# A change to a kernel

A Trainium2 kernel in raw Bass. Each change is traced through the code before it is run; then its result is given, and at the end why.

## The inputs

From the reference program:

~~~python
D_MODEL = 2048
BATCH = 1
SEQ = 512
DEPTH = 1
DEC_BATCH = 8
DEC_SEQ = 8
PAST_LEN = 4096
PAGE_SIZE = 128
D_MIX = D_MODEL
HEAD_DIM = 128
A_WIDTH = D_MIX // 2
A_HEADS = A_WIDTH // HEAD_DIM
B_WIDTH = D_MIX - A_WIDTH
B_GROUPS = B_WIDTH // HEAD_DIM
CHUNK = 128
CONV_W = 3
D_FF = ((8 * D_MODEL) // 3 + 255) // 256 * 256
IN_COLS = 2 * A_WIDTH + 3 * B_WIDTH
EPS = 1e-6
kernel_name = "hybrid_chunk_sgu_shortconv_convffn_step"
_drawn_inputs = setup_inputs
def setup_inputs(seed: int = 0) -> dict:
    key = jax.random.key(seed)
    ks = jax.random.split(key, 24)
    f32 = jnp.float32
    nrm = lambda k, s, sc=1.0: (jax.random.normal(k, s, f32) * sc)
    gain = lambda k, s: 1.0 + 0.1 * jax.random.normal(k, s, f32)
    return {
        "x_prompt": nrm(ks[0], (BATCH, SEQ, D_MODEL)),
        "x_sample": nrm(ks[1], (DEC_BATCH, DEC_SEQ, D_MODEL)),
        "state_conv_mix": nrm(ks[2], (DEPTH, DEC_BATCH, CONV_W - 1, B_WIDTH)),
        "state_conv_ffn": nrm(ks[3], (DEPTH, DEC_BATCH, CONV_W - 1, D_FF)),
        "norm_mix_g": gain(ks[4], (DEPTH, D_MODEL)),
        "w_in": nrm(ks[5], (DEPTH, D_MODEL, IN_COLS), D_MODEL ** -0.5),
        "sgu_norm_g": gain(ks[6], (DEPTH, A_WIDTH)),
        "w_s": nrm(ks[7], (DEPTH, A_HEADS, CHUNK, CHUNK), CHUNK ** -0.5),
        "b_s": gain(ks[8], (DEPTH, A_HEADS, CHUNK)),
        "conv_mix_w": nrm(ks[9], (DEPTH, CONV_W, B_WIDTH), CONV_W ** -0.5),
        "conv_mix_b": nrm(ks[10], (DEPTH, B_WIDTH), 0.01),
        "out_norm_a_g": gain(ks[11], (DEPTH, A_WIDTH)),
        "out_norm_b_g": gain(ks[12], (DEPTH, B_WIDTH)),
        "w_out": nrm(ks[13], (DEPTH, D_MIX, D_MODEL), D_MIX ** -0.5),
        "norm_ffn_g": gain(ks[14], (DEPTH, D_MODEL)),
        "w_gate": nrm(ks[15], (DEPTH, D_MODEL, D_FF), D_MODEL ** -0.5),
        "w_up": nrm(ks[16], (DEPTH, D_MODEL, D_FF), D_MODEL ** -0.5),
        "conv_ffn_w": nrm(ks[17], (DEPTH, CONV_W, D_FF), CONV_W ** -0.5),
        "conv_ffn_b": nrm(ks[18], (DEPTH, D_FF), 0.01),
        "w_down": nrm(ks[19], (DEPTH, D_FF, D_MODEL), D_FF ** -0.5),
        "final_norm_g": gain(ks[20], (D_MODEL,)),
    }
def setup_inputs(seed=0):
    import zlib
    import numpy as np
    out = dict(_drawn_inputs(seed))
    spreads = {}
    factors = {'conv_mix_b': 8.0, 'conv_ffn_b': 8.0}
    for name, (base, spread) in spreads.items():
        noise = np.random.default_rng([zlib.crc32(name.encode()), seed]).standard_normal(out[name].shape)
        drawn = base * np.exp(spread * noise) if base else spread * noise
        out[name] = __import__('jax').numpy.asarray(drawn.astype(out[name].dtype))
    for name, factor in factors.items():
        out[name] = (out[name] * factor).astype(out[name].dtype)
    return out
~~~

## The kernel

This version passes the check below. Parts that the changes do not touch are left out, as marked.

~~~python
from contextlib import ExitStack
import concourse.bass as bass
from concourse import mybir
F32 = mybir.dt.float32
F32R = mybir.dt.float32r
ALU = mybir.AluOpType
ACT = mybir.ActivationFunctionType
ds = bass.ds
P = 128
def build_layer(nc, x_prompt, x_sample, state_conv_mix, state_conv_ffn, norm_mix_g, w_in, sgu_norm_g,
                w_s, b_s, conv_mix_w, conv_mix_b, out_norm_a_g, out_norm_b_g, w_out, norm_ffn_g,
                w_gate, w_up, conv_ffn_w, conv_ffn_b, w_down, final_norm_g,
# ... lines 13 to 16 left out
    FF = w_gate.shape[2]
# ... lines 18 to 21 left out
    HALF = T // 2
# ... lines 23 to 25 left out
    FT = FF // P
    PK = KT // 2
    PJ = KT // 2
    STD = 4
    PAIRS = FT // 2
    VISITS = KT // 2
    CHUNKS = ((0, 3), (3, 3), (6, 4), (10, 4), (14, 4), (18, 4))
    LAST_V = VISITS * (len(CHUNKS) - 1)
    X2_CHUNK = 2
    JM = 4
# ... lines 36 to 39 left out
    NQ = 7
    N_LAST = N0 + NQ * (FT - STD - 1)
    D0 = N0 + NQ * (FT - STD)
# ... lines 43 to 47 left out
    with ctx:
# ... lines 49 to 56 left out
        def sb(name, shape, dt=F32, at=None):
            n = 4
            for s in shape[1:]:
                n *= s
            n = -(-n // 32) * 32
            off = place[0] if at is None else at
            if at is None:
                place[0] += n
                assert place[0] <= base + ARENA, (name, place[0] - base)
            return nc.alloc_sbuf_tensor_at(name, shape, dt, offset=off)
# ... lines 67 to 69 left out
        h_at = place[0]
# ... lines 71 to 92 left out
        FORM = 2 * PJ * HALF * 4
# ... lines 94 to 96 left out
        raw = sb("raw", [P, 2, PK, P])
# ... lines 98 to 128 left out
        rows_end = place[0] + ROWS * FT * 4
# ... lines 130 to 135 left out
        hq = sb("hq", [P, 4, 2, PJ, HALF], F32R, at=h_at)
        tq = sb("tq", [P, 2, 2, PJ, HALF], F32R, at=n_at)
        raw_c = sb("raw_c", [P, PK, P], at=h_at + 2 * FORM)
        raw_d = sb("raw_d", [P, PK, P], at=h_at + 2 * FORM + 4096)
        raw_e = sb("raw_e", [P, PK, P], at=h_at + 2 * FORM + 8192)
        snap = sb("snap", [P, HALF], at=h_at + 2 * FORM + 17280)
        stage_b = sb("stage_b", [P, 2, 2, HALF], F32R, at=h_at + 2 * FORM + 12288)
        SLOT = JM * 2 * HALF * 4
        slots = [sb(f"form{n}", [P, JM, 2, HALF], F32R, at=h_at + n * SLOT) for n in (0, 1, 2, 3, 9, 10, 8, 7, 6, 4, 5, 11)]
        down0 = sb("down0", [P, JM, 2, 2, P], at=raw_at)
        down1 = sb("down1", [P, JM, 2, 2, P], at=w_hi_at + 8192)
        down_v0 = sb("down_v0", [P, 3, 2, 2, P], at=h_at + 2 * FORM + 8192)
        dw_hi = sb("dw_hi", [P, 4, JM, P], F32R, at=w_hi_at)
        dw_lo = sb("dw_lo", [P, 4, JM, P], F32R, at=w_lo_at)
        down_s = sb("down_s", [P, 2, JM, P], at=w_lo_at + 8192)
        down_s0 = sb("down_s0", [P, 3, P], at=h_at + 2 * FORM + 14336)
        assert 2 * FORM + 14336 + 3 * P * 4 <= 2 * FORM + 17280 and len(slots) * SLOT == 6 * FORM
        out_nat = sb("out_nat", [P, TB + 1, DM], at=h_at + 4 * SLOT)
# ... lines 154 to 174 left out
        raw_landed = [sem(f"raw_landed{i}") for i in range(2)]
        hi_ready = sem("hi_ready")
        lo_ready = sem("lo_ready")
        piece_done = sem("piece_done")
        down_landed = [sem(f"down_landed{i}") for i in range(2)]
        form_landed = [sem(f"form_landed{i}") for i in range(12)]
        s13_ready = sem("s13_ready")
# ... lines 182 to 186 left out
        bank_read = sem("bank_read")
        b12_read = sem("b12_read")
        c_landed = sem("c_landed")
        d_landed = sem("d_landed")
        sum_done = sem("sum_done")
# ... lines 192 to 288 left out
        act_scratch = nc.dram_tensor("act_scratch", [P, NQ * PAIRS * T], F32).ap()
        act_forms = act_scratch.rearrange("p (t j s) -> p t j s", t=NQ, j=PAIRS)
# ... lines 291 to 295 left out
        def down_sum(v):
            n = visit(v)[1]
            return down_s0[:, 0:n] if v == 0 else down_s[:, v % 2, 0:n]
        def down_form(v, k):
            n = visit(v)[1]
# ... lines 301 to 307 stand in the diff
        def act_round(r):
            return ((ue[:, 0:2, :], slice(0, 2)), (ue[:, 0:5:4, :], slice(2, 5, 2)),
                    (ue[:, 1:3, :], slice(3, 7, 3)), (ue[:, 0:1, :], slice(5, 6)))[r]
        def first_piece(i, u):
            return i * (4 * NQ) + (N0 - 4 * NQ + NQ * u)
        def banks(v):
            if v < LAST_V:
                b = 4 * (v % 2)
                return b, b + 1, b + 2, b + 3
            a, c, d = ((0, 2, 3), (2, 3, 0), (3, 0, 2))[(v - LAST_V) % 3]
# ... lines 318 to 320 left out
        def _(sp):
            def load(q, c, src, first=False):
                if not first:
                    sp.wait_ge(lo_ready, q - 1)
# ... lines 325 to 327 left out
                sp.dma_start(dst, src).then_inc(raw_landed[c % 2], 16)
# ... lines 329 to 335 left out
            sp.dma_start(vec_nat[0:KT, :], norm_mix_g[0].rearrange("(t c) -> t c", c=P)).then_inc(gain_landed, 16)
            for tb in range(TB + 1):
                if tb < TB:
                    sp.dma_start(x_nat[tb][:, :], xp[tb * P:(tb + 1) * P, :]).then_inc(xnat_landed[tb], 16)
                else:
                    sp.dma_start(x_nat[tb][0:SAMP, :], xs).then_inc(xnat_landed[tb], 16)
# ... lines 342 to 361 left out
            def quad_loads(i, u, first=False):
                n, f = first_piece(i, u), i * 4 + u
                def part(w, e, dst, landed):
                    sp.dma_start(dst, wpart(w, f, e)).then_inc(landed, 16)
                if first:
                    sp.wait_ge(lo_ready, n - 1)
                    part(w_gate, 0, raw[:, 0], raw_landed[0])
                    sp.wait_ge(b12_read, 1)
                    part(w_up, 0, raw_c[:, :, :], c_landed)
                    part(w_up, 1, raw_d[:, :, :], d_landed)
                    sp.wait_ge(lo_ready, n)
# ... lines 373 to 385 stand in the diff
                for u in range(4):
                    quad_loads(i, u)
            for v in range(VISITS * len(CHUNKS)):
                f0, n, g = visit(v)
                if v == 0:
                    sp.wait_ge(stage_b_out, 16 * (PAIRS - 2))
                    sp.wait_ge(sum_done, 4 * (FT - STD))
                sp.wait_ge(lo_ready, N_LAST + 5 if v < 2 else D0 + NQ * (v - 1))
                sp.dma_start(down_buf(v)[:, 0:n].rearrange("p j e n c -> p (j e) (n c)"),
                             w_down[0][2 * f0 * P:2 * (f0 + n) * P, g * 2 * P:(g + 1) * 2 * P].rearrange(
                                 "(k p) c -> p k c", p=P)).then_inc(down_landed[v % 2], 16)
            for n, tb in enumerate((1, 3)):
                sp.wait_ge(out_a, n + 1)
                sp.dma_start(y_prompt[0][tb * P:(tb + 1) * P, :], out_nat[:, tb, :]).then_inc(stored_sp, 16)
            sp.wait_ge(rows_out, 5 * 16)
            sp.wait_ge(v_out[0], 16 * HEADS // 2)
            sp.wait_ge(v_out[1], 16 * HEADS // 2)
            sp.wait_ge(stored_sp, 2 * 16)
            sp.wait_ge(stored, 3 * 16)
        @block.gpsimd
        def _(pool):
# ... lines 407 to 552 left out
            def load_form(k, *free):
                f0, n = CHUNKS[k // NQ]
                pool.wait_ge(*free)
                g.dma_start(slots[k % 12][:, 0:n].bitcast(F32).rearrange("p j s t -> p (j s t)"),
                            act_forms[:, k % NQ, f0:f0 + n, :].rearrange("p j s -> p (j s)")
                            ).then_inc(form_landed[k % 12], 16)
            def add_x2(n, v):
                pool.wait_ge(bank_read, 4 * v + 4)
                g.dma_start(X[:, 2 * n:2 * n + 2, :].rearrange("p k t -> p (k t)"),
                            x2_scratch[:, 2 * n * T:(2 * n + 2) * T], accum_op=ALU.add).then_inc(x_back[n], 16)
            def sums13(v):
                pool.wait_ge(down_landed[v % 2], 16 * (v // 2 + 1))
                if v == 1:
                    pool.wait_ge(piece_done, D0)
                g.tensor_tensor(down_sum(v), down_form(v, 6), down_form(v, 5), ALU.add).then_inc(s13_ready, 1)
                g.tensor_tensor(down_form(v, 6), down_form(v, 0), down_form(v, 6), ALU.subtract).then_inc(s13_ready, 1)
            def snap_add(v, n, ready, j, half):
                pool.wait_ge(ready, v + 1)
                xt = X[:, j, half * HALF:(half + 1) * HALF]
                g.tensor_tensor(xt, xt, snaps[:, n, :], ALU.add).then_inc(snap_added, 1)
            def fin_sum(j):
                pool.wait_ge(fsq_ready, j + 1)
                pool.wait_ge(facc_done, j + 1)
                g.tensor_tensor(facc[:, :], facc[:, :], fin_sq[j % 2][:, :], ALU.add).then_inc(facc_done, 1)
            pool.wait_ge(act_stored, 16 * 10)
            pool.wait_ge(stage_b_out, 16 * 2)
            for k, n in ((0, 1), (1, 1), (2, 3), (3, 3), (4, 2), (5, 4), (6, 2)):
                if k == 2:
                    pool.wait_ge(down_landed[0], 16)
                load_form(k, piece_done, N_LAST + n)
            store_act(PAIRS - 1, 0)
            sums13(0)
            rows_ffn(FT - 1)
            for v in range(VISITS * len(CHUNKS)):
                ch, gv = v // VISITS, v % VISITS
                if v == 1:
                    pool.wait_ge(rows_staged, 1)
                    g.dma_start(new_ffn_prompt[0, 0].rearrange("r (t c) -> (r t) c", c=P), ffn_stage[0:2 * FT, 0, :]).then_inc(rows_out, 16)
                    rows = new_ffn_sample[0].rearrange("b k (t c) -> (b k t) c", c=P)
                    g.dma_start(rows[0:5 * P, :].rearrange("(n p) c -> p n c", p=P), ffn_stage[:, 1:6, :]).then_inc(rows_out, 16)
                    g.dma_start(rows[5 * P:2 * NB * FT, :], ffn_stage[0:2 * NB * FT - 5 * P, 6, :]).then_inc(rows_out, 16)
                    g.dma_start(new_mix_prompt[0, 0].rearrange("r (t c) -> (r t) c", c=P), mix_stage[0:16, 0, :]).then_inc(rows_out, 16)
                    g.dma_start(new_mix_sample[0].rearrange("b k (t c) -> (b k t) c", c=P), mix_stage[:, 1, :]).then_inc(rows_out, 16)
                if v == 2:
                    pool.wait_ge(rows_out, 5 * 16)
                    g.memset(facc[:, :], 0.0).then_inc(facc_done, 1)
                if ch == X2_CHUNK + 1:
                    pool.wait_ge(x_back[gv], 16)
                if v >= VISITS:
                    pool.wait_ge(bank_read, 4 * (v - VISITS) + 4)
                    snap_add(v, 0, p1_snap, 2 * gv, 0)
                if v > LAST_V:
# ... lines 605 to 607 left out
                if v + 1 < VISITS * len(CHUNKS):
                    sums13(v + 1)
# ... lines 610 to 639 left out
        def _(act):
# ... lines 641 to 818 left out
            def act_hi(j, r, first=False):
# ... lines 820 to 832 left out
                else:
                    last = isinstance(j, int) and j == PAIRS - 1
                    act.wait_ge(act_stored, j * 48 + 16 * (r + 1 - (r == 3 and not last)))
                a.activation(st[:, :, 0, :], act_round(r)[0], ACT.Copy).then_inc(acthi_ready, 1)
            def a_landed(i, u):
                return i * 64 + (u * 16 + 16 * (G0 // 2 + 2 * STD + 1) - 64)
            def cd_landed(i, u):
                return i * 64 + (u * 16 + 16 - 64)
            def sums(i, u, k):
                return i * 16 + (u * 4 + k - 16)
            def form_hi(i, u, t):
# ... lines 844 to 857 stand in the diff
                    js = slice(4 * h, 4 * h + 4)
                    act.wait_ge(t_sub, subs - 1 + h)
                    a.activation(dst(js), x(js), ACT.Copy).then_inc(t_hi, 1)
            def std_quad(q):
# ... lines 862 to 866 left out
                else:
                    if q == STD - 1:
# ... lines 869 to 898 left out
                elif q == 2:
                    act.wait_ge(t_lo, 6)
                    t_form_hi(lambda js: xqr(js, 0, 1), lambda js: xq(js, 1, 0), 8)
            for q in range(STD):
                std_quad(q)
            def quad(i, u, prev=True, last=False):
                q = i * 4 + u
                j = i * 2 + (-1, 0, 0, 1)[u]
                n = first_piece(i, u)
                b = 4 * (u % 2)
                nxt = (i, u + 1) if u < 3 else (i + 1, 0)
# ... lines 910 to 922 stand in the diff
                a.activation(up_sum[:, HALF:T], ps[:, b + 1, 0:HALF], ACT.Copy).then_inc(s5_done, 1)
# ... lines 924 to 927 left out
                act.wait_ge(c11_done, q - (STD - 1))
                a.activation(snap[:, :], ps[:, b, 0:HALF], ACT.Copy).then_inc(s2_done, 1)
                tap2_ffn(q)
                if last:
# ... lines 932 to 959 left out
            def bank_snap(v, n, k, bank, done):
                act.wait_ge(piece_done, D0 + NQ * v + k + 1)
                if v > VISITS:
                    act.wait_ge(snap_added, 3 * (v - 1 - VISITS) + n + 1)
                elif v >= 1:
                    act.wait_ge(bank_read, 4 * (v - 1) + (1, 4, 2)[n])
                a.activation(snaps[:, n, :], ps[:, bank, 0:HALF], ACT.Copy).then_inc(done, 1)
            def last_tile(j, read):
                act.wait_ge(bank_read, read)
# ... lines 969 to 977 left out
            for v in range(VISITS * len(CHUNKS)):
                gv, m = v % VISITS, NQ * v
# ... lines 980 to 985 left out
                if v > LAST_V:
                    last_tile(2 * gv - 1, 4 * v)
                down_hi(m + 5)
                down_hi(m + 6)
                bank_snap(v, 2, 3, bank_a, u2_snap)
                if v == 0:
                    rows_stage()
                elif v in (2, 4, 6):
                    act_hi(PAIRS - 1, v // 2)
                more = v + 1 < VISITS * len(CHUNKS)
                if more:
                    down_hi(m + 7)
                    down_hi(m + 8)
                if v >= LAST_V:
# ... lines 1000 to 1013 left out
        def _(dve):
# ... lines 1015 to 1017 left out
            def split_lo(q, c):
                dve.wait_ge(hi_ready, q + 1)
                v.tensor_tensor(w_lo[:, c % 4], raw[:, c % 2], w_hi[:, c % 4].bitcast(F32),
                                ALU.subtract).then_inc(lo_ready, 1)
# ... lines 1022 to 1032 left out
            def x_lo(u):
# ... lines 1034 to 1037 left out
                v.tensor_tensor(h_lo[at], xg_of(kq, n), h_hi[at].bitcast(F32), ALU.subtract).then_inc(xlo_ready, 1)
# ... lines 1039 to 1269 left out
            def act_lo(j, r):
                st = act_stage(j, r)[0]
                dve.wait_ge(acthi_ready, j * 4 + (r + 1))
                v.tensor_tensor(st[:, :, 1, :], act_round(r)[0], st[:, :, 0, :].bitcast(F32),
                                ALU.subtract).then_inc(act_ready, 1)
            def act_t1(j):
                dve.wait_ge(act_prod, j * 2 + 1)
                v.tensor_tensor(ue[:, 1, :], ue[:, 2, :], ue[:, 0, :], ALU.subtract).then_inc(act_sub, 1)
            def act_t32(j):
                dve.wait_ge(act_prod, j * 2 + 2)
                v.tensor_tensor(ue[:, 2, :], ue[:, 4, :], ue[:, 2, :], ALU.subtract).then_inc(act_sub, 1)
                v.tensor_tensor(ue[:, 1, :], ue[:, 4, :], ue[:, 1, :], ALU.subtract).then_inc(act_sub, 1)
            def act_t4(j):
                dve.wait_ge(act_sub, j * 4 + 3)
                dve.wait_ge(act_ready, j * 4 + 2)
                v.tensor_tensor(ue[:, 0, :], ue[:, 1, :], ue[:, 0, :], ALU.subtract).then_inc(act_sub, 1)
            def t_form(dst, in0, in1, done):
                for h in range(2):
# ... lines 1288 to 1291 left out
                    v.tensor_tensor(dst(js), in0(js), in1(js), ALU.subtract).then_inc(done, 1)
            t_count = [0]
            def form_lo(i, u, t):
                n = first_piece(i, u) + t
                c = (N0 + NQ * u + t) % 4
                dve.wait_ge(hi_ready, n + 1)
                v.tensor_tensor(w_lo[:, c], quad_form(t), w_hi[:, c].bitcast(F32), ALU.subtract).then_inc(lo_ready, 1)
            def cd_landed(i, u):
                return i * 64 + (u * 16 + 16 - 64)
            def sums(i, u, k):
                return i * 16 + (u * 4 + k - 16)
            def sum1(i, u):
                dve.wait_ge(c_landed, cd_landed(i, u))
                dve.wait_ge(d_landed, cd_landed(i, u))
# ... lines 1306 to 1318 stand in the diff
                n = G0 + 4 * q
                if q < STD - 1:
                    split2_lo(n + 4, 0)
                else:
                    form_lo(1, 0, 0)
                    sum1(1, 0)
# ... lines 1325 to 1331 stand in the diff
                    act_lo(0, 2)
                    t_form(lambda js: xqr(js, 1, 1), lambda js: xq(js, 0, 1), lambda js: xqr(js, 0, 0).bitcast(F32), t_lo)
# ... lines 1334 to 1345 left out
                    act_t32(q // 2)
                if q < STD - 1:
# ... lines 1348 to 1353 stand in the diff
                if q == 0:
                    t_form(lambda js: xq(js, 0, 0), lambda js: xq(js, 0, 1), lambda js: xq(js, 0, 0), t_sub)
                    t_form(lambda js: tq[:, 0, 1, js], lambda js: xq(js, 0, 0), lambda js: tq[:, 0, 0, js].bitcast(F32), t_lo)
                    dve.wait_ge(t_lo, 2)
                    t_form(lambda js: xq(js, 0, 0), lambda js: xq(js, 1, 1), lambda js: xq(js, 0, 0), t_sub)
                elif q == 1:
# ... lines 1360 to 1362 left out
                elif q == 2:
                    t_form(lambda js: xqr(js, 1, 0), lambda js: xq(js, 1, 0), lambda js: xqr(js, 0, 1).bitcast(F32), t_lo)
            sum4(1, 0)
            def up2(q, n, b):
                dve.wait_ge(piece_done, n)
                dve.wait_ge(s5_done, q - (STD - 1))
                v.tensor_tensor(up_sum[:, HALF:T], ps[:, b, 0:HALF], up_sum[:, HALF:T], ALU.add)
            def c21(q, b):
                dve.wait_ge(s4_done, q - (STD - 1))
                v.tensor_tensor(up_sum[:, 0:HALF], ps[:, b, 0:HALF], up_sum[:, 0:HALF], ALU.subtract).then_inc(quad_read, 1)
            def times_gate(q, j, odd):
                dve.wait_ge(act_ready, j * 4 + odd)
                to = ue[:, 4 if odd else 2, :]
                dve.wait_ge(quad_read, q - (STD - 1))
# ... lines 1377 to 1381 left out
            def quad(i, u, prev=True, last=False):
                q = i * 4 + u
                n = first_piece(i, u)
                b = 4 * (u % 2)
                nxt = (i, u + 1) if u < 3 else (i + 1, 0)
                j = i * 2 + (-1, 0, 0, 1)[u]
                if prev:
# ... lines 1389 to 1395 stand in the diff
                        act_t1(j)
                    else:
                        act_t32(j)
                form_lo(i, u, 4)
# ... lines 1400 to 1407 stand in the diff
                act_lo(j, 0 if u % 2 else 2)
                dve.wait_ge(piece_done, n + 5)
                dve.wait_ge(s2_done, q - (STD - 1))
                dve.wait_ge(rows_saved, q + HEADS)
                m = SEQ - HALF
                v.tensor_tensor(zpad[:, 2 + HALF:2 + SEQ], ps[:, b + 1, 0:m], snap[:, 0:m], ALU.add)
                v.tensor_tensor(zs[:, :, 2:], samp8(ps[:, b + 1, m:HALF]), samp8(snap[:, m:HALF]),
                                ALU.add).then_inc(z_ready, 1)
                gate_conv(q)
                if last:
                    down_lo(0)
                    down_s2(0)
# ... lines 1420 to 1422 left out
                else:
# ... lines 1424 to 1431 stand in the diff
            def down_lo(m):
                n = visit(m // NQ)[1]
                dve.wait_ge(hi_ready, D0 + m + 1)
                v.tensor_tensor(dw_lo[:, m % 4, 0:n], down_form(m // NQ, m % NQ), dw_hi[:, m % 4, 0:n].bitcast(F32),
                                ALU.subtract).then_inc(lo_ready, 1)
            def down_s2(vi):
                dve.wait_ge(s13_ready, 2 * vi + 2)
                v.tensor_tensor(down_form(vi, 3), down_form(vi, 1), down_form(vi, 0), ALU.subtract).then_inc(s24_ready, 1)
            def down_s4(vi):
                dve.wait_ge(s24_ready, 2 * vi + 1)
                v.tensor_tensor(down_form(vi, 4), down_form(vi, 2), down_form(vi, 3), ALU.subtract).then_inc(s24_ready, 1)
# ... lines 1443 to 1454 left out
            def add_c(vi, j):
                dve.wait_ge(piece_done, D0 + NQ * vi + 3)
# ... lines 1457 to 1460 left out
                v.tensor_tensor(X[:, j, 0:HALF], snaps[:, 0, :] if vi < VISITS else X[:, j, 0:HALF], ps[:, banks(vi)[2], 0:HALF], ALU.add).then_inc(bank_read, 1)
            def add_b(vi, j):
                dve.wait_ge(piece_done, D0 + NQ * vi + 5)
# ... lines 1464 to 1467 left out
                v.tensor_tensor(X[:, j, HALF:T], snaps[:, 2, :] if vi < VISITS else X[:, j, HALF:T], ps[:, banks(vi)[1], 0:HALF], ALU.add).then_inc(bank_read, 1)
            def sub_d(vi, j):
                dve.wait_ge(piece_done, D0 + NQ * vi + 6)
                xt, d = X[:, j + 1, 0:HALF], ps[:, banks(vi)[3], 0:HALF]
                if vi < VISITS:
                    v.tensor_scalar(xt, d, -1.0, None, ALU.mult).then_inc(bank_read, 1)
                else:
                    v.tensor_tensor(xt, xt, d, ALU.subtract).then_inc(bank_read, 1)
# ... lines 1476 to 1528 left out
        def _(pe):
# ... lines 1530 to 1534 left out
            def gemm(q, c, p, q1=None, mid=None, q3=None):
                for half in range(2):
                    cols = slice(half * HALF, (half + 1) * HALF)
                    for s in range(2):
                        if half == 0:
                            pe.wait_ge(lo_ready, q + s + 1)
                        for k in range(PK):
                            kk = s * PK + k
                            last = three(pair(p, half), w_hi[:, (c + s) % 4, k, :], w_lo[:, (c + s) % 4, k, :],
# ... lines 1544 to 1549 left out
            def gemm2_by_k(q, ready, after):
                for kk in range(KT):
                    s, k = kk // PK, kk % PK
                    pe.wait_ge(ready, kk + 1)
                    for tile in range(2):
# ... lines 1555 to 1557 left out
                        for half in range(2):
                            cols = slice(half * HALF, (half + 1) * HALF)
                            last = three(pair(tile, half), w_hi[:, c, k, :], w_lo[:, c, k, :],
# ... lines 1561 to 1571 left out
            def x_transposes(tb):
                n = P if tb < TB else SAMP
                pe.wait_ge(xnat_landed[tb], 16)
                for kq in range(4):
# ... lines 1576 to 1578 left out
                    for k in range(4):
                        last = te.transpose(ps[:, 4 + kq, k * n:(k + 1) * n],
# ... lines 1581 to 1594 left out
            def params_t():
# ... lines 1596 to 1599 left out
                for r in range(4 + 2 * NB):
                    b, c = (6, r) if r < 11 else (7, r - 11)
                    last = te.transpose(ps[:, b, c * FT:(c + 1) * FT], ffn_nat[:, r, :], ident[0:FT, 0:FT])
# ... lines 1603 to 1610 left out
            for half in range(2):
                cols = slice(half * HALF, (half + 1) * HALF)
                pe.wait_ge(xlo_ready, 4 * 3 if half == 0 else 4 * (TB + 1))
                for tile in range(2):
                    if half == 0 and tile == 1:
                        pe.wait_ge(vec_ready, 3)
                    for s in range(2):
# ... lines 1618 to 1620 left out
                        for k in range(PK):
                            kk = s * PK + k
                            last = three(pair(tile, half), w_hi[:, c, k, :], w_lo[:, c, k, :],
# ... lines 1624 to 1654 left out
            def y_ssq(n):
# ... lines 1656 to 1658 left out
                for cols, out in ((slice(0, SEQ), ps[:, SSQ_BANK, :]), (slice(SEQ, T), ssq_samp)):
                    te.matmul(out, ones_r[:, :], sq_hi[:, cols], start=True, stop=False)
                    last = te.matmul(out, ones_r[:, :], sq_lo[:, cols], start=False, stop=True)
# ... lines 1662 to 1672 left out
            def step_u(i, s, q):
                pe.wait_ge(tile_read, i + (HEADS - 1))
                v_transposes(i - 1)
                def sums():
                    pe.wait_ge(v_ready, i)
                    y_ssq(i - 2)
# ... lines 1679 to 1712 left out
            def first_quad():
                for half in range(2):
                    for s in range(2):
                        for k in range(PK):
# ... lines 1717 to 1719 left out
                            for tile in range(2):
                                c = tile + 2 * s
                                if half == 0 and k == 0:
                                    pe.wait_ge(lo_ready, G0 + c + 1)
                                last = three(ps[:, 2 * tile + half, 0:HALF], w_hi[:, c, k, :], w_lo[:, c, k, :],
                                             hq[:, 2 * half + e, 0, j, :], hq[:, 2 * half + e, 1, j, :], kk == 0, kk == KT - 1)
                                if half == 1 and k == PK - 1:
                                    last.then_inc(piece_done, 1)
            def std_quad(q):
# ... lines 1729 to 1732 left out
                for tile, half in ((0, 1), (1, 1), (0, 0), (1, 0)) if q == STD - 1 else ((0, 0), (0, 1), (1, 0), (1, 1)):
                    for s in range(2):
                        c = 2 * tile + s
                        if half == halves[0]:
                            pe.wait_ge(lo_ready, G0 + 4 * q + c + 1)
                        for k in range(PK):
                            kk = s * PK + k
                            e, j = kk % 2, kk // 2
                            last = three(ps[:, b + 2 * tile + half, 0:HALF], w_hi[:, c, k, :], w_lo[:, c, k, :],
                                         hq[:, 2 * half + e, 0, j, :], hq[:, 2 * half + e, 1, j, :], kk == 0, kk == KT - 1)
                        if half == halves[1]:
                            last.then_inc(piece_done, 1)
                        elif q == STD - 1 and tile == 1 and s == 1:
                            last.then_inc(b12_read, 1)
            first_quad()
            pe.wait_ge(rms_ready, KT + 3)
# ... lines 1749 to 1758 stand in the diff
            def product(i, u, t, bank, start, stop):
                n = first_piece(i, u) + t
                c = (N0 + NQ * u + t) % 4
                pe.wait_ge(lo_ready, n + 1)
                for j in range(PJ):
                    out = ps[:, bank, 0:HALF]
                    te.matmul(out, w_hi[:, c, j, :], b_form(t, 0, j), start=start and j == 0, stop=False, skip_group_check=True)
                    te.matmul(out, w_hi[:, c, j, :], b_form(t, 1, j), start=False, stop=False, skip_group_check=True)
                    last = te.matmul(out, w_lo[:, c, j, :], b_form(t, 0, j), start=False, stop=stop and j == PJ - 1,
                                     skip_group_check=True)
                last.then_inc(piece_done, 1)
            def quad(i, u, first=False):
                q = i * 4 + u
                b = 4 * (u % 2)
                if first and u < 2:
# ... lines 1774 to 1784 stand in the diff
                product(i, u, 3, b, False, False)
                pe.wait_ge(s5_done, q - (STD - 1))
                product(i, u, 4, b + 1, False, True)
                if first and u == 0:
                    pe.wait_ge(t_lo, 8)
                product(i, u, 5, b + 3, True, True)
                pe.wait_ge(s2_done, q - (STD - 1))
                product(i, u, 6, b, False, True)
            for u in range(4):
                quad(1, u, first=True)
            with pe.Fori(2, FT // 4) as i:
                for u in range(4):
                    quad(i, u)
            def states_t():
                pe.wait_ge(rows_saved, HEADS + FT)
                pe.wait_ge(act_prod, FT)
                flat = ffn_rows[:, :, :].rearrange("p r t -> p (r t)")
                for n in range(7):
                    at, m = (0, 2 * FT) if n == 0 else (2 * FT + (n - 1) * P, min(P, 2 * NB * FT - (n - 1) * P))
                    te.transpose(ps[0:m, 4 + n // 4, (n % 4) * P:(n % 4 + 1) * P], flat[:, at:at + m], ident[:, :])
                te.transpose(ps[0:16, 6, 0:P], mix_rows[:, 0:2, :].rearrange("p r t -> p (r t)"), ident[:, :])
                te.transpose(ps[:, 6, P:2 * P], mix_rows[:, 2:, :].rearrange("p r t -> p (r t)"),
                             ident[:, :]).then_inc(rows_t, 1)
            def down_product(vi, k, bank, start, stop):
                m = NQ * vi + k
                n = visit(vi)[1]
                form = NQ * (vi // VISITS) + k
                pe.wait_ge(lo_ready, D0 + m + 1)
                if vi % VISITS == 0:
                    pe.wait_ge(form_landed[form % 12], 16 * (form // 12 + 1))
                act_f = slots[form % 12]
                out = ps[:, bank, 0:HALF]
                for j in range(n):
                    te.matmul(out, dw_hi[:, m % 4, j, :], act_f[:, j, 0, :], start=start and j == 0, stop=False, skip_group_check=True)
                    te.matmul(out, dw_hi[:, m % 4, j, :], act_f[:, j, 1, :], start=False, stop=False, skip_group_check=True)
                    last = te.matmul(out, dw_lo[:, m % 4, j, :], act_f[:, j, 0, :], start=False, stop=stop and j == n - 1,
                                     skip_group_check=True)
                last.then_inc(piece_done, 1)
            def out_t(j):
# ... lines 1824 to 1827 left out
                else:
                    pe.wait_ge(bank_read, 4 * LAST_V)
                for b in range(TB):
                    te.transpose(ps[:, 4 + 2 * s, b * P:(b + 1) * P], fin_g[s][:, b * P:(b + 1) * P], ident[:, :])
                te.transpose(ps[0:SAMP, 5 + 2 * s, 0:P], fin_g[s][:, SEQ:T], ident[:, :]).then_inc(f_t, 1)
            for vi in range(VISITS * len(CHUNKS)):
                ba, bb, bc, bd = banks(vi)
                j = 2 * (vi % VISITS)
                if vi == 1:
                    pe.wait_ge(rows_staged, 1)
                elif vi > LAST_V:
                    pe.wait_ge(bank_read, 4 * vi - 3)
                elif vi >= 2:
                    pe.wait_ge(bank_read, 4 * (vi - 1))
                down_product(vi, 0, ba, True, False)
                if vi > LAST_V:
                    pe.wait_ge(bank_read, 4 * vi - 2)
                down_product(vi, 1, bb, True, False)
                if vi > LAST_V:
                    out_t(j - 2)
                    pe.wait_ge(bank_read, 4 * vi - 1)
                down_product(vi, 2, bc, True, True)
                pe.wait_ge(p1_snap, vi + 1)
                down_product(vi, 3, ba, False, False)
                pe.wait_ge(p5_snap, vi + 1)
                down_product(vi, 4, bb, False, True)
                if vi > LAST_V:
                    out_t(j - 1)
                    pe.wait_ge(bank_read, 4 * vi)
                down_product(vi, 5, bd, True, True)
                if vi == 0:
                    states_t()
                pe.wait_ge(u2_snap, vi + 1)
                down_product(vi, 6, ba, False, True)
            out_t(14)
            out_t(15)
            pe.wait_ge(facc_done, KT + 1)
            for tb in range(TB + 1):
                n = P if tb < TB else SAMP
                last = te.matmul(ps[0:n, 0, tb:tb + 1], facc[:, tb * P:tb * P + n], ones[:, 0:1], start=True, stop=True)
            last.then_inc(fssq_done, 1)
_INS = ["x_prompt", "x_sample", "state_conv_mix", "state_conv_ffn", "norm_mix_g", "w_in", "sgu_norm_g", "w_s",
        "b_s", "conv_mix_w", "conv_mix_b", "out_norm_a_g", "out_norm_b_g", "w_out", "norm_ffn_g", "w_gate",
        "w_up", "conv_ffn_w", "conv_ffn_b", "w_down", "final_norm_g"]
# ... lines 1872 to 1889 left out
~~~

## The check

Each version is built for the chip and then run in the instruction-level simulator with its race detector on. The run must end, and the outputs must be finite and agree with the reference within bounds. A version can fail by a data race, a semaphore race, a deadlock, NaN or inf, wrong values, a read of memory that it has not written, or a refusal by the build. The simulator fills memory that was never written with NaN and refuses most reads of bytes that still belong to an earlier tile.

## Change 1, to the kernel above

~~~diff
--- before.py
+++ after.py
@@ -301,7 +301,7 @@
             e, odd = ((0, 0), None, (1, 0), (0, 0), (1, 0), (1, 1), (0, 1))[k] or (0, 0)
             return down_sum(v) if k == 1 else down_buf(v)[:, 0:n, e, odd, :]
         def quad_form(t):
-            return (raw[:, 0], raw_e[:, :, :], raw[:, 1], raw_e[:, :, :], raw[:, 1], raw_d[:, :, :], raw_c[:, :, :])[t]
+            return (raw[:, 1], raw[:, 0], raw_e[:, :, :], raw_e[:, :, :], raw[:, 1], raw_d[:, :, :], raw[:, 0])[t]
         def act_stage(j, r):
             own = r == 2 and not (isinstance(j, int) and j in (0, PAIRS - 1))
             return (stage_b if own else stage)[:, 0:1 if r == 3 else 2], own
@@ -373,13 +373,13 @@
                     part(w_gate, 1, raw[:, 1], raw_landed[1])
                 else:
                     sp.wait_ge(sum_done, i * 16 + (u * 4 - 16))
-                    part(w_gate, 0, raw[:, 0], raw_landed[0])
+                    part(w_up, 0, raw_c[:, :, :], c_landed)
                     sp.wait_ge(lo_ready, n - 2)
                     part(w_gate, 1, raw[:, 1], raw_landed[1])
                     sp.wait_ge(lo_ready, n - 1)
                     part(w_up, 1, raw_d[:, :, :], d_landed)
                     sp.wait_ge(lo_ready, n)
-                    part(w_up, 0, raw_c[:, :, :], c_landed)
+                    part(w_gate, 0, raw[:, 0], raw_landed[0])
             for u in range(4):
                 quad_loads(1, u, first=u == 0)
             with sp.Fori(2, FT // 4) as i:
@@ -844,14 +844,12 @@
                 n = first_piece(i, u) + t
                 c = (N0 + NQ * u + t) % 4
                 act.wait_ge(piece_done, n - 3)
-                if t == 0:
-                    act.wait_ge(raw_landed[0], a_landed(i, u))
-                elif t == 2:
-                    act.wait_ge(raw_landed[1], a_landed(i, u))
+                if t < 2:
+                    act.wait_ge(raw_landed[1 - t], a_landed(i, u))
                 elif t == 5:
                     act.wait_ge(d_landed, cd_landed(i, u))
                 else:
-                    act.wait_ge(sum_done, sums(i, u, {1: 1, 3: 2, 4: 3, 6: 4}[t]))
+                    act.wait_ge(sum_done, sums(i, u, {2: 1, 3: 2, 4: 3, 6: 4}[t]))
                 a.activation(w_hi[:, c], quad_form(t), ACT.Copy).then_inc(hi_ready, 1)
             def t_form_hi(dst, x, subs):
                 for h in range(2):
@@ -910,13 +908,13 @@
                 form_hi(i, u, 3)
                 if prev:
                     silu(q - 1)
-                act.wait_ge(piece_done, n + 1)
+                act.wait_ge(piece_done, n + 2)
                 act.wait_ge(z_ready, q + HEADS)
                 a.activation(snap[:, :], ps[:, b, 0:HALF], ACT.Copy).then_inc(s1_done, 1)
                 form_hi(i, u, 4)
                 if prev and u % 2 == 0:
                     act_hi(j, 1)
-                act.wait_ge(piece_done, n + 2)
+                act.wait_ge(piece_done, n + 3)
                 if u % 2 == 0:
                     act.wait_ge(act_ready, j * 4 + 2)
                 act.wait_ge(act_prod, q)
@@ -1306,13 +1304,13 @@
                 dve.wait_ge(lo_ready, first_piece(i, u))
                 v.tensor_tensor(raw_e[:, :, :], raw_c[:, :, :], raw_d[:, :, :], ALU.add).then_inc(sum_done, 1)
             def sum2(i, u):
-                dve.wait_ge(lo_ready, first_piece(i, u) + 2)
+                dve.wait_ge(lo_ready, first_piece(i, u) + 3)
                 v.tensor_tensor(raw_e[:, :, :], raw_e[:, :, :], raw[:, 0], ALU.subtract).then_inc(sum_done, 1)
             def sum3(i, u):
+                dve.wait_ge(sum_done, sums(i, u, 3))
+                v.tensor_tensor(raw[:, 0], raw[:, 0], raw_c[:, :, :], ALU.subtract).then_inc(sum_done, 1)
+            def sum4(i, u):
                 dve.wait_ge(sum_done, sums(i, u, 2))
-                v.tensor_tensor(raw_c[:, :, :], raw[:, 0], raw_c[:, :, :], ALU.subtract).then_inc(sum_done, 1)
-            def sum4(i, u):
-                dve.wait_ge(lo_ready, first_piece(i, u) + 3)
                 v.tensor_tensor(raw[:, 1], raw[:, 1], raw_e[:, :, :], ALU.subtract).then_inc(sum_done, 1)
             for q in range(STD):
                 b = 4 * (q % 2)
@@ -1325,7 +1323,6 @@
                 gate_conv(q)
                 if q == STD - 1:
                     form_lo(1, 0, 1)
-                    sum2(1, 0)
                 if q == 1:
                     t_form(lambda js: tq[:, 1, 1, js], lambda js: xq(js, 0, 0), lambda js: tq[:, 1, 0, js].bitcast(F32), t_lo)
                 elif q == 2:
@@ -1348,6 +1345,7 @@
                     split2_lo(n + 6, 2)
                 else:
                     form_lo(1, 0, 2)
+                    sum2(1, 0)
                 act_lo(q // 2, q % 2)
                 if q % 2 == 1:
                     act_t4(q // 2)
@@ -1389,7 +1387,6 @@
                     up2(q - 1, n, 4 - b)
                     c21(q - 1, 4 - b)
                 form_lo(i, u, 3)
-                sum3(i, u)
                 if prev:
                     times_gate(q - 1, j, 1 - u % 2)
                     if u % 2:
@@ -1400,8 +1397,9 @@
                 if prev and u % 2 == 0:
                     act_lo(j, 1)
                     act_t4(j)
+                sum3(i, u)
                 form_lo(i, u, 5)
-                dve.wait_ge(piece_done, n + 3)
+                dve.wait_ge(piece_done, n + 2)
                 dve.wait_ge(s1_done, q - (STD - 1))
                 v.tensor_tensor(zpad[:, 2:2 + HALF], ps[:, b + 2, 0:HALF], snap[:, :], ALU.add).then_inc(c11_done, 1)
                 form_lo(i, u, 6)
@@ -1424,8 +1422,8 @@
                     form_lo(*nxt, 0)
                     sum1(*nxt)
                     form_lo(*nxt, 1)
+                    form_lo(*nxt, 2)
                     sum2(*nxt)
-                    form_lo(*nxt, 2)
                     sum4(*nxt)
                 if u % 2 == 0:
                     act_lo(j, 3)
@@ -1749,10 +1747,10 @@
             for q in range(1, STD):
                 std_quad(q)
             def b_form(t, part, j):
-                if t in (0, 2, 4):
-                    return hq[:, (0, 1, 3)[t // 2], part, j, :]
-                if t in (1, 3):
-                    return tq[:, t // 2, part, j, :]
+                if t in (0, 1, 4):
+                    return hq[:, {0: 1, 1: 0, 4: 3}[t], part, j, :]
+                if t in (2, 3):
+                    return tq[:, t - 2, part, j, :]
                 if t == 6:
                     return Xr[:, 2 * j + part, part * HALF:(part + 1) * HALF]
                 return Xr[:, 2 * j + part, (1 - part) * HALF:(2 - part) * HALF]
@@ -1774,11 +1772,11 @@
                     pe.wait_ge(act_prod, STD - 1 + u)
                 else:
                     pe.wait_ge(quad_read, q - (STD + 1))
-                product(i, u, 0, b, True, False)
+                product(i, u, 0, b + 2, True, True)
+                product(i, u, 1, b, True, False)
                 if first and u == 0:
                     pe.wait_ge(t_lo, 2)
-                product(i, u, 1, b + 1, True, False)
-                product(i, u, 2, b + 2, True, True)
+                product(i, u, 2, b + 1, True, False)
                 if first and u == 0:
                     pe.wait_ge(t_lo, 4)
                 pe.wait_ge(s1_done, q - (STD - 1))
~~~

### Trace

1. The hunks, in order.
- `quad_form`: t0 is `raw[:, 1]`, t1 `raw[:, 0]`, t2 `raw_e`, and t6 `raw[:, 0]` instead of `raw_c`.
- `quad_loads`, non-first branch: `raw_c` loads first and `raw[:, 0]` last.
- `form_hi`: landing and `sum_done` waits are renumbered.
- ACT `quad`: two `piece_done` waits rise by one (banks b and b+1).
- `sum2`, `sum3`, `sum4`: new waits, and `sum3` writes `raw[:, 0]`.
- DVE standard loop: `sum2(1, 0)` moves behind `form_lo(1, 0, 2)`.
- DVE `quad`: `sum3` moves behind `form_lo` 4, the `zpad` wait becomes `n + 2`, and `sum2(*nxt)` follows `form_lo(*nxt, 2)`.
- PE `b_form` and `quad`: products 0, 1, 2 go to banks b+2, b, b+1 with hq1, hq0, tq0.

2. Algebra. Before, t0 was raw0·hq0 into b, t1 was (c+d)·tq0 into b+1, and t2 was raw1·hq1 into b+2. Now t0 is raw1·hq1 into b+2, t1 is raw0·hq0 into b, and t2 is (c+d)·tq0 into b+1. Forms 3 to 5 keep their values, and t6 is still raw0−raw_c. `tq[:, t - 2, ...]` gives tq0 for t2 and tq1 for t3, behind `t_lo` 2 and 4. Every product has the same pair and bank as before.

3. PSUM. Product t raises `piece_done` to n+t+1. The first snap reads b at n+2, after t1. PE waits for `s1_done` before product 3 adds to b. The copy of b+1 waits n+3, after t2, and product 4 waits for `s5_done`. `zpad` reads b+2 at n+2, after t0 has finished. Does the first product into b+2 overrun an old reader? The `quad_read` wait `q-(STD+1)` covers `c21` of quad q−2, which DVE issues behind that quad's `zpad` read. The Trainium skill's TensorE and PSUM pages call the VectorE queue strict FIFO, and the `c11_done` to `s2_done` to product 6 chain also precedes `c21`. This closes.

4. Sums for (1,0), where first_piece is N0 and the targets are 1 to 4. `sum1` makes 1. `sum2` waits for lo N0+3, so forms 0, 1 and 2 have been read from raw1, raw0 and raw_e; it makes 2. `sum4` waits for 2 and overwrites raw1, whose t0 reads are finished; it makes 3. `sum3` waits for 3 and overwrites raw0, already read by t1 and by `sum2`; it makes 4. Form waits `{2: 1, 3: 2, 4: 3, 6: 4}` match. The landing of raw0 reaches `sum2` through `form_hi` 1, `hi_ready` and `form_lo` 1. These close.

5. Steady loads, previous quad starting at n−7. `raw_c` reloads after all four of its sums, and `sum3` was its last reader. raw1 reloads at `n - 2`, after t4's lo. `raw_d` reloads at `n - 1`, after t5. raw0 reloads at `n`, after t6. A middle trip, i=5, u=2: n = N0+126, the `sum_done` wait is 80+8−16 = 72, and the previous quad's `sum3` is number 72. This closes, since each reload waits for the last reader under the new naming.

6. Can anything deadlock? In the first quad, raw1 comes last, after `b12_read` and lo N0. `form_hi(1,0,0)` already waits for piece N0−3, whose increment is in the second half of the last standard quad, after `b12_read`. The splits up to N0 precede it on DVE. `sum3` before `form_lo` 5 needs only `sum4`, and the DVE work ahead of it needs ACT's form 4 and `act_hi(j, 1)`. `form_hi(nxt, 2)` needs `sum1`, where formerly the earlier `form_hi(nxt, 1)` did, so that dependence is looser. Part of the ACT order is left out, but no printed pair closes a cycle.

7. The last trip and what follows it. FF is 5632, so FT is 44; the last quad is i=10, u=3, with n = N0+280−28+21 = N0+273 = `N_LAST`. D0 is N_LAST+7. The SP loop for `down_buf` is unchanged. At v=0 it waits `stage_b_out` 320, `sum_done` 160 and `lo_ready` N_LAST+5. At v=1 it waits only for N_LAST+5 again, then starts its DMA. Which buffer is that?

8. The body of `down_buf` is left out, but the printed allocations bound it. `down_v0` has three tiles and sits at 2*FORM+8192, with `down_s0` beside it for `v == 0`. `down1` is at `w_hi_at + 8192`, which is w_hi slots 2 and 3 (each 4096 bytes). At lo N_LAST+5 forms 5 and 6 still need all their slots: t5 is piece N_LAST+5 and t6 is N_LAST+6, and four consecutive pieces t3 to t6 use all four slots. A load into `down1` there would have overwritten live weights in the passing version. That leaves `down0`, at `raw_at`, for v=1. Its three tiles are 3*2*2*128*4 = 6144 bytes, covering all 4096 bytes of raw0 and half of raw1.

9. Was that wait enough before? raw1's last reader was t4, done at lo N_LAST+5. raw0's last reader was `sum3`, done at `sum_done` 160. t6 read `raw_c`, at h_at+2*FORM, outside both down buffers. So the old waits were exact for raw.

10. Now t6 reads `raw[:, 0]`. `form_hi(10, 3, 6)` waits for `piece_done` N_LAST+3 and `sum_done` 160, then reads raw0; `form_lo(10, 3, 6)` reads it again and makes lo N_LAST+7. The v=1 DMA writes raw0 once lo is N_LAST+5 and sums are 160. DVE issues `form_lo` 4, then `sum3`, then `form_lo` 5, the z adds' first half and `form_lo` 6, so both thresholds are met before t6 is split. Does another SP wait cover it? `stage_b_out` counts stage stores of earlier pairs and nothing printed ties it to t6. The v=0 DMA is not waited on, and it would not order readers on ACT and DVE anyway. The DMA write and the two reads are therefore unordered.

11. Other effects. If the DMA lands early, t6's weights are also corrupt and the last tile is wrong, but the overlap comes first. Neither v=0 nor v=2 adds a problem: `down_v0` overlays `raw_e`, whose last readers are t3 and `sum4`, and v=2 waits for D0+7.

12. Weighing. The algebra, banks, sums and in-loop reloads hold. The fault lies at the handover to the down projection: the raw0 buffer now lives until N_LAST+7 while the v=1 load is released at N_LAST+5. The buffer choice at v=1 is inferred from the allocations, with strong support. The expected first failure is a race report between that DMA write and the form 6 reads of `raw[:, 0]`.

Verdict before the run: it fails with a data race (chance of passing: 5 in 100).

### Result

The version failed with a data race.

~~~text
RaceCondition: Single-core race (core 0)
WRITE(form0_104) without proper synchronization with prior op READ(hq_97) which is PE instruction #12990, but this WRITE is only synchronized with PE instructions through #12987. The current op is SDMA packets on SWDGE queue 0 (qPoolDynamic) engines 0,1,2,3,4,5,6,7,8,9,10,11,12,13,14,15 (#129 on engine 0).
Prior Instruction I-13522 :  PE Matmult out=[dt.float32@ps_set+2048:[[4096, 128], [1, 288]]] in=[dt.float32r@hq_97_set:[[18432, 128], [1, 288]], dt.float32r@w_lo_71_set+2048:[[4096, 128], [1, 128]]] start_tensor_calc=False stop_tensor_calc=False tile_size=(128, 128) tile_position=(0, 0) 
Current Instruction I-1082 :  PL DMACopy wait:S[piece_done]>=402 out=[dt.float32@form0_104_set:[[2304, 128], [1, 1728]]] in=[dt.float32@act_scratch_set:[[88704, 128], [1, 1728]]] queue=qPoolDynamic mode=Copy oob_is_err=True cce_op=AluOpType.bypass single_packet=False ant_dge_precooked=False  update:S[form_landed0]+=16
~~~

## Trying a fix

The message sets the Pool DMA into `form0`, released by `piece_done` 402, against PE matmul #12990, still reading `hq`; synchronization reaches only #12987. With `N_LAST` 401, 402 is `N_LAST + 1`: product 0. `form0` and `form1` overlay `hq` 0, which the new `b_form` gives to product 1, finished at `N_LAST + 2`. The matmul agrees: bank b = 4, `w_lo` slot (128+21+1) % 4 = 2. Forms 0 and 1 need 2. Forms 4 and 6 overlay `tq` 0, read by product 2, so their count is 3, though earlier Pool waits already cover them. Waiting at the loads keeps the new product order. Steps 7 to 10 found the same slip: `v == 1` must wait for lo `D0`, because form 6 reads `raw[:, 0]`.

~~~diff
--- before.py
+++ after.py
@@ -391,5 +391,5 @@
                     sp.wait_ge(stage_b_out, 16 * (PAIRS - 2))
                     sp.wait_ge(sum_done, 4 * (FT - STD))
-                sp.wait_ge(lo_ready, N_LAST + 5 if v < 2 else D0 + NQ * (v - 1))
+                sp.wait_ge(lo_ready, N_LAST + 5 if v == 0 else D0 + NQ * (v - 1))
                 sp.dma_start(down_buf(v)[:, 0:n].rearrange("p j e n c -> p (j e) (n c)"),
                              w_down[0][2 * f0 * P:2 * (f0 + n) * P, g * 2 * P:(g + 1) * 2 * P].rearrange(
@@ -577,5 +577,5 @@
             pool.wait_ge(act_stored, 16 * 10)
             pool.wait_ge(stage_b_out, 16 * 2)
-            for k, n in ((0, 1), (1, 1), (2, 3), (3, 3), (4, 2), (5, 4), (6, 2)):
+            for k, n in ((0, 2), (1, 2), (2, 3), (3, 3), (4, 3), (5, 4), (6, 3)):
                 if k == 2:
                     pool.wait_ge(down_landed[0], 16)
~~~

Each form load now waits for the product that last reads its bytes. For `v == 1` the SP wait becomes `D0`, which `form_lo` 6 reaches after both reads of `raw[:, 0]`. Neither wait adds a cycle in the printed code: PE's last quad needs neither these form loads nor the `v == 1` weights. Semaphore totals and space stay unchanged. Left-out later form loads may still assume the old reader order, but they likely overlay forms whose last product kept its number. Chance of passing: 88 in 100.

The patched version passed the check.

The pass confirms the counts for `form0` and `form1`; the patched version was not run on a chip. It cures the race, starting those loads one product later. The `tq` overlay rests on the left-out `n_at`, and the `v == 1` hunk on the left-out `down_buf`; neither was tested alone. Every listed form load's wait covers the last reader of its bytes, but not every count is the lowest that does: entries `(2, 3), (3, 3)` count product 2, though product 0 last reads `hq[:, 1]`.

## Why change 1 failed

The deciding rule, that a buffer's release count must follow its last reader, comes from the code. Before the change product 0 was the last reader of `hq[:, 0]`, so its count was exact. A chip could be harmed too: nothing printed holds the DMA back while TensorE reads `hq[:, 0]`, so the last quad's product can take overwritten activations (not run).

The trace in hindsight. The forecast was right, but by a wrong cause. The trace never examined `load_form`, `slots` or their `piece_done` waits. Step 12 is false in "The expected first failure is a race report between that DMA write and the form 6 reads": the report names the `form0` load instead. Steps 7 to 10 recount correctly: 160 sums, lo N_LAST+5, 6144 bytes. Their `raw[:, 0]` race looks real but was not reported, and it rests on the left-out `down_buf` body. The patched version does not have it, because v=1 there waits for `lo_ready` D0, which is N_LAST+7. The runs do not settle whether the checker would have reported it, since both mends were tried together.

To carry over. When a change reorders which operand each product reads, recount every later write into those operands' memory, for activations as well as weights, against the new last reader.
